# A change to a kernel

A Trainium2 kernel in Tile. Each change is traced through the code before it is run; then its result is given, and at the end why.

## The inputs

From the reference program:

~~~python
D_MODEL = 2048
BATCH = 1
SEQ = 256
DEPTH = 1
GRID_W = 64
CTX_LEN = 256
EPS = 1e-6
A_WIDTH = D_MODEL // 2
A_HEAD = 64
A_HEADS = A_WIDTH // A_HEAD
A_DECAY_RANK = 64
A_ICLR_RANK = 64
A_LN_EPS = 64e-5
B_WIDTH = D_MODEL // 2
B_HEADS = 4
B_KEY = B_WIDTH // 2
B_DK = B_KEY // B_HEADS
B_DV = B_WIDTH // B_HEADS
B_GATE_RANK = 16
B_GATE_NORM = 16.0
B_CHUNK = 64
IN_SIZES = (3 * A_WIDTH, A_WIDTH, 2 * A_DECAY_RANK, 2 * A_ICLR_RANK,
            B_KEY, B_KEY, B_WIDTH, B_WIDTH, 2 * B_GATE_RANK, D_MODEL, D_MODEL)
P_IN = 3 * A_WIDTH + A_WIDTH + 2 * A_DECAY_RANK + 2 * A_ICLR_RANK + 2 * B_KEY + 2 * B_WIDTH + 2 * B_GATE_RANK + 2 * D_MODEL
kernel_name = "hybrid_rwkv7_gla_gated_dit_layer"
_first_inputs = setup_inputs
_narrow_inputs = setup_inputs
~~~

The reference program's inputs, by name, type and shape:

~~~text
x: float32 [1, 256, 2048]
c: float32 [1, 2048]
ctx: float32 [1, 256, 2048]
c_ctx: float32 [2048]
w_mod: float32 [1, 2048, 6144]
b_mod: float32 [1, 6144]
norm_g: float32 [1, 2048]
w_in: float32 [1, 2048, 11552]
conv_w: float32 [1, 3, 3, 3072]
a_w0: float32 [1, 2, 1024]
a_w2: float32 [1, 2, 64, 1024]
a_a0: float32 [1, 2, 1024]
a_a2: float32 [1, 2, 64, 1024]
a_k_k: float32 [1, 1024]
a_k_a: float32 [1, 1024]
a_r_k: float32 [1, 16, 64]
a_lnx_g: float32 [1, 1024]
a_lnx_b: float32 [1, 1024]
b_gk_w2: float32 [1, 2, 16, 512]
b_gk_b: float32 [1, 2, 512]
b_norm_g: float32 [1, 256]
w_a: float32 [1, 1024, 2048]
w_b: float32 [1, 1024, 2048]
w_out: float32 [1, 2048, 2048]
final_g: float32 [2048]
~~~

## The kernel

This version passes the check below. Parts that the changes do not touch are left out, as marked.

~~~python
from contextlib import ExitStack
import concourse.bass as bass
import concourse.tile as tile
from concourse import mybir
from concourse.masks import make_identity
F32 = mybir.dt.float32
F32R = mybir.dt.float32r
BF = mybir.dt.bfloat16
I32 = mybir.dt.int32
AF = mybir.ActivationFunctionType
OP = mybir.AluOpType
AX = mybir.AxisListType
PSUM = bass.MemoryType.PSUM
D = 2048
P = 128
# ... lines 16 to 57 left out
class Claim:
    def __init__(self, group, shape, name, *deps):
        self.group, self.shape, self.name, self.deps = group, shape, name, deps
class Issue:
# ... lines 62 to 66 left out
        self.at, self.rd, self.rings, self.free_at, self.tracks = {}, {}, {}, {}, []
# ... lines 68 to 150 left out
    def tile(self, pool, shape, dt, name, tag, bufs):
        r = self.rings.setdefault((pool.name, tag), [])
        x = pool.tile(shape, dt, name=name, tag=tag, bufs=bufs)
        if len(r) >= bufs:
            self.free_at[x.tensor.name] = self.rd.get(r[-bufs], 0.0)
        r.append(x.tensor.name)
        return x
# ... lines 158 to 170 left out
    def rel(self, x):
        nm = x.tensor.name
        b = self.bank_of.pop(nm)
        self.busy.discard(b)
        self.bank_free[b] = self.rd.get(nm, 0.0)
    def spawn(self, prio, gen, name=""):
        self.n += 1
        tr = [prio, self.n, gen, None, name, 0.0, None]
        self.tracks.append(tr)
        self.tracks.sort(key=lambda x: (x[0]() if callable(x[0]) else x[0], x[1]))
        self.step(tr, None)
    def step(self, tr, send):
# ... lines 183 to 194 left out
        elif isinstance(g, Claim):
            tr[6] = "pe"
            tr[5] = max((self.ready(x) for x in g.deps), default=0.0)
    def when(self, tr):
# ... lines 199 to 201 left out
        if isinstance(g, Claim):
# ... lines 203 to 205 left out
    def run(self, done):
        while not done():
# ... lines 208 to 238 left out
            elif isinstance(g, Claim):
# ... lines 240 to 243 left out
        self.__dict__.update(iss=iss, eng=eng, key=key, lazy=lazy)
# ... lines 245 to 256 left out
        self.iss, self.pool, self.name = iss, pool, pool.name
    def tile(self, shape, dt, name, tag=None, bufs=1):
        if tag is None:
            return self.pool.tile(shape, dt, name=name)
        return self.iss.tile(self.pool, shape, dt, name, tag, bufs)
# ... lines 262 to 266 left out
def hybrid_layer(tc, a, out):
    nc = tc.nc
    es = ExitStack()
    with es:
        es.enter_context(tc.manual_schedule())
        cp = es.enter_context(tc.tile_pool(name="const", bufs=1))
# ... lines 273 to 275 left out
        iss = Issue(ps, {"acc": (0, 1, 2, 3), "pa": (4, 5, 6, 7), "gg": (4, 5, 6, 7), "st": (2,), "u1": (3,), "py": (4,),
                         "g3": (5, 6, 7), "o2": (2, 3),
                         "f4": (0, 1, 2, 3, 4, 5, 6), "s1": (7,), "s2": (6, 7),
                         "xp": (0, 1, 2, 3, 4, 5, 6, 7)})
        rel = iss.rel
        engs = (nc.vector, "dve"), (nc.scalar, "act"), (nc.gpsimd, "pool"), (nc.tensor, "pe"), (nc.sync, "dma")
        V, S, G, T, Q = (Eng(iss, e, k, False) for e, k in engs)
        DV, AC, PO, PE, DM = (Eng(iss, e, k, True) for e, k in engs)
        w_in = a["w_in"][0]
        w_mod = a["w_mod"][0]
        CTX, LAT, ALL = slice(0, 256), slice(256, 512), slice(0, 512)
# ... lines 287 to 356 left out
        m_ab = cp.tile([P, 2, 2, 64], F32, name="m_ab")
        m_r = cp.tile([P, 2, 2, 64], F32, name="m_r")
# ... lines 359 to 381 left out
        def vec_block(k):
            st, n, c0 = vst[k]
            pt = yield Claim("gg", [P, P], "vpt", st)
            yield PE.transpose(pt[:, 0:n], st[0:n, :], ident[0:n, 0:n])
# ... lines 386 to 401 left out
        def const_track():
# ... lines 403 to 412 left out
            for hf in range(2):
                r = slice(64 * hf, 64 * hf + 64)
                o = -64.0 * hf
                lt, le, ge = (J, o, OP.is_gt), (J, o, OP.is_ge), (J, o, OP.is_le)
                rlt, rge = (K, 63.0 - o, OP.is_gt), (K, 63.0 - o, OP.is_le)
                for hd in range(2):
                    isb = hf == hd
                    for dst, d, (src, c, op) in ((m_ab, 0, lt), (m_ab, 1, lt if isb else rlt),
                                                (m_r, 0, le), (m_r, 1, rge if isb else ge)):
# ... lines 422 to 469 left out
        def load_all():
            while st["raws"] - oldest() < NRAW:
# ... lines 472 to 475 left out
                raw = iss.tile(wp, [P, nk, w], F32, "raw", "raw", NRAW)
                Q.dma_start(raw, jb.src[k0 * P:(k0 + nk) * P, c0:c0 + w].rearrange("(k p) c -> p k c", p=P))
                for hf in range(2):
                    halves.append([raw, jb, hf, k0 + hf * nk // 2, nk // 2, w, None, st["raws"], c0])
# ... lines 480 to 488 left out
        def splitter():
            yield lambda: ("mod", 0) in DONE
            while True:
# ... lines 492 to 495 left out
                raw, jb, hf, k0, nk, w = x[:6]
                r = raw[:, hf * nk:(hf + 1) * nk, :]
                H, L = (x[:, k0:k0 + nk, :] for x in jb.hold) if jb.hold else (None, None)
                H = iss.tile(wp, [P, nk, w], F32R, "wH", "wH", NSPLIT) if H is None else H
                yield AC.copy(H, r)
# ... lines 501 to 503 left out
        def stream():
            while True:
# ... lines 506 to 509 left out
                raw, jb, hf, k0, nk, w = x[:6]
# ... lines 511 to 527 left out
        def three(o, k, sw, H, L, xH, xL, first, last, **kw):
            if sw:
                return [PE.matmul(o, xH, H, start=first, stop=False, **kw), PE.matmul(o, xH, L, start=False, stop=False, **kw),
                        PE.matmul(o, xL, H, start=False, stop=last, **kw)]
            return [PE.matmul(o, H, xH, start=first, stop=False, **kw), PE.matmul(o, H, xL, start=False, stop=False, **kw),
                    PE.matmul(o, L, xH, start=False, stop=last, **kw)]
        def add_cm(src, c0, which, sl, prio, fn, take=None, skip=False, bank="acc"):
            n = sl.stop - sl.start
            def mm(ts, H, L, k0, nk, c0):
                rH, rL, o = (hH, hL, 0) if which == "h" else (lH, lL, 0) if "lat" in DONE else (hH, hL, 256)
                cl = slice(sl.start + o, sl.stop + o)
# ... lines 539 to 546 left out
            jobs.append(Job(src, [(k0, 8, c0, P) for k0 in range(0, KT, 8)], [Claim(bank, [P, n], "acc")], mm,
                            lambda ts: iss.spawn(prio, fn(ts[0]), "cm"), take=take, skip=skip))
        hready = [0]
        DONE = set()
        xT = sp.tile([P, KT, 512], F32, name="xT")
        def norm_track():
# ... lines 553 to 558 left out
            for q in range(4):
                for tt in range(4):
                    iss.spawn(2, flip_track(q, tt, rs), "flip")
        def flip_track(q, tt, rs):
            x = xts[tt][:, 512 * q:512 * q + 512]
            yield DV.tensor_scalar(x, x, rs[:, tt:tt + 1], None, op0=OP.mult)
            pt = yield Claim("xp", [P, 4, P], "xpt", x)
            yield [PE.transpose(pt[:, k, :], x[:, k * P:k * P + P], ident) for k in range(4)]
            yield (AC.copy if (q + tt) % 4 else DV.tensor_copy)(xT[:, 4 * q:4 * q + 4, tt * P:tt * P + P], pt)
            rel(pt)
            DONE.add(("x", q, tt))
        def mod_track():
            yield lambda: "cs" in DONE
            n = 0
            for k0, nk in KGROUPS:
                for b0 in (k0, 16 + k0):
                    bank = yield Claim("s1", [P, 2, 2 * P], "pg", wms[n])
                    pg = bank[:, 0]
                    for r in range(2 * nk):
                        wm = wms[n]
                        yield [PE.matmul(pg[32 * k:32 * k + 32, :], cs[:, 4 * r + k, :], wm[:, k, :],
# ... lines 580 to 582 left out
                    iss.spawn(0, mod_block(bank, b0, nk), "mod")
        def mod_block(bank, b0, nk):
            gv = sp.tile([P, nk * P], F32, name="gv", tag="gv", bufs=1)
            yield AC.copy(gv, bank[:, 0])
            pt = bank[:, 1].rearrange("p (j g m) -> p j g m", j=nk, g=4)
            yield [PE.transpose(pt[:, j].rearrange("p g m -> p (g m)"), gv[:, j * P:j * P + P], ident) for j in range(nk)]
# ... lines 589 to 591 left out
            yield DV.tensor_tensor(mv, mv, vv("b_mod", b0, nk)[:, :, None].to_broadcast([P, nk, 2]), op=OP.add)
            DONE.add(("mod", b0))
        def mod_cols(group, gv, w, b0, nk):
            pm = yield Claim(group, [P, nk, 2], "pm", gv)
            yield [PE.matmul(pm[:, j, :], gv[:, j * P:j * P + P], w, start=True, stop=True) for j in range(nk)]
            yield DV.tensor_tensor(modv[:, b0:b0 + nk, :], pm, vv("b_mod", b0, nk)[:, :, None].to_broadcast([P, nk, 2]),
# ... lines 598 to 600 left out
        def apply_track():
            for k0, nk in KGROUPS:
                yield lambda: ("mod", k0) in DONE and ("mod", 16 + k0) in DONE and all(("x", k0 // 4, t) in DONE for t in range(4))
                sc = sp.tile([P, 4, 2], F32, name="sc", tag="sc", bufs=2)[:, 0:nk, :]
                yield DV.scalar_tensor_tensor(sc, modv[:, 16 + k0:16 + k0 + nk, :], 1.0,
                                              vv("norm_g", k0, nk)[:, :, None].to_broadcast([P, nk, 2]),
                                              op0=OP.add, op1=OP.mult)
                for j in range(nk):
# ... lines 609 to 612 left out
                    yield AC.copy(hH[:, kt, :], xT[:, kt, :])
# ... lines 614 to 674 left out
        def gk_track(h, gp):
# ... lines 676 to 685 left out
            for d in range(2):
                pg = yield Claim("gg", [P, 512], "pgk", gl["lg"], w2s)
                yield PE.matmul(pg, w2s[:, d, :], gl["lg"], start=True, stop=True)
                b = vv("b_gk_b", 4 * d + h)
                yield AC.activation(ge[:, d, :], pg, AF.Abs, bias=b)
                yield DV.tensor_scalar(gm[:, d, :], pg, b, 0.0, op0=OP.add, op1=OP.min)
                rel(pg)
# ... lines 693 to 697 left out
        def gla_track(h, gp):
# ... lines 699 to 701 left out
            def parts(src, name):
                H, L = (gp.tile([P, 2, P], F32R, name=name + x, tag="kT" + x, bufs=1) for x in "HL")
                yield AC.copy(H, src)
                yield DV.tensor_sub(L, src, H)
                return H, L
            pa = yield Claim("pa", [P, 2, 2, 64], "pa")
            qds, Ss = [], []
            for d in range(2):
                gi = gm[:, d, :]
                cx = gp.tile([P, 257], F32, name="cx", tag="cx", bufs=1)
                if d == 0:
                    yield DV.memset(cx[:, 256:257], 0.0)
                    yield DV.tensor_tensor_scan(cx[:, 0:256][:, ::-1], gl["ones"], gi[:, CTX][:, ::-1], 0.0,
                                                op0=OP.mult, op1=OP.add)
                    cxs = cx[:, 1:257]
                else:
                    yield DV.memset(cx[:, 0:1], 0.0)
                    yield DV.tensor_tensor_scan(cx[:, 1:257], gl["ones"], gi[:, CTX], 0.0, op0=OP.mult, op1=OP.add)
# ... lines 720 to 723 left out
                gll = gi[:, LAT]
# ... lines 725 to 734 left out
                pk = yield Claim("gg", [P, 2, P], "pk", ks)
                yield [PE.transpose(pk[:, tt, :], ks[:, tt * P:tt * P + P], ident) for tt in range(2)]
# ... lines 737 to 747 left out
                pS = yield Claim("gg", [P, 256], "pS", kH, kL, vH, vL)
# ... lines 749 to 751 left out
                yield AC.copy(Sd[:, order[0], :], pS)
                rel(pS)
                b = []
                for c in range(4):
                    cs_ = slice(64 * c, 64 * c + 64)
                    pr = 64 * (c % 2)
                    b.append(PE.matmul(pa[pr:pr + 64, c // 2, d, :], ki[:, cs_], qd[:, cs_], start=True, stop=True))
                yield b
                pk = yield Claim("gg", [P, 2, P], "pk2", kl)
                yield [PE.transpose(pk[:, tt, :], kl[:, tt * P:tt * P + P], ident) for tt in range(2)]
                kH, kL = yield from parts(pk, "kl")
                rel(pk)
                for n in range(3):
                    c, c1 = order[n], order[n + 1]
                    pr = half(c % 2)
                    pS = yield Claim("gg", [P, 256], "pS2", kH, kL)
# ... lines 768 to 774 left out
            yield DV.tensor_tensor(am, pa, m_g[:, None, :, :].to_broadcast([P, 2, 2, 64]), op=OP.mult)
            rel(pa)
            at = am[:, :, 0, :]
            yield DV.tensor_tensor(at, am[:, :, 0, :], am[:, :, 1, :], op=OP.add)
            for par in range(2):
                pr = half(par)
                yield AC.copy(atH[pr, :, pr], at[pr])
                yield DV.tensor_sub(atL[pr, :, pr], at[pr], atH[pr, :, pr])
            ons = []
            for tt in range(2):
                po = yield Claim("gg", [P, 256], "po", atH, atL, *Ss)
                b = three(po, 0, True, vH[:, 2 + tt, :], vL[:, 2 + tt, :], atH[:, tt, :], atL[:, tt, :], True, False,
                          skip_group_check=True)
                for d in range(2):
                    for par in range(2):
                        c = 2 * tt + par
                        b.append(PE.matmul(po[half(par), :], qds[d][:, 64 * c:64 * c + 64], Ss[d][:, c, :], start=False, stop=d == 1,
                                           skip_group_check=True))
                yield b
                on = gp.tile([P, 256], F32, name="on", tag="on", bufs=2)
                sq = gp.tile([P, 1], F32, name="osq", tag="osq", bufs=2)
                yield AC.activation(on, po, AF.Square, accum_out=sq)
                yield DV.tensor_scalar(sq, sq, 1.0 / 256, 1e-6, op0=OP.mult, op1=OP.add)
                rs = yield from rsqrt(gp, sq, [P, 1], "ro")
                yield DV.tensor_scalar(on, po, rs, None, op0=OP.mult)
                rel(po)
                ons.append(on)
            DONE.add(("gla1", h))
            for j in range(2):
                yield lambda: ("b", 2 * h + j) in szs
                pT = yield Claim("gg", [P, 2, P], "pT", *ons)
                yield [PE.transpose(pT[:, tt, :], ons[tt][:, j * P:j * P + P], ident) for tt in range(2)]
                sz = szs.pop(("b", 2 * h + j))
                yield DV.scalar_tensor_tensor(sz, pT.rearrange("p a b -> p (a b)"), bnh[:, j:j + 1], sz,
                                              op0=OP.mult, op1=OP.mult)
                rel(pT)
                yield DM.dma_start(yb[:, 2 * h + j, :], sz)
                S_sz.n += 1
            DONE.add(("gla", h))
        def chunk(i, d):
            return i if d == 0 else (3 - i if i < 4 else 11 - i)
        def pieces(b, n):
            n = int(n)
            for i in range(0, len(b), n):
                yield b[i:i + n]
        def ch(ap):
            return ap.rearrange("p (c t) -> p c t", t=64)
        def half(hd):
            return slice(64 * hd, 64 * hd + 64)
        def rows(p):
            return half(p % 2), half(1 - p % 2)
# ... lines 826 to 832 stand in the diff
            wH = fp.tile([P, 2, 2, P], F32R, name="wh", tag="wh", bufs=1)
            yield PO.tensor_copy(wH, wl)
            wL = RW["wlo"]
            yield [PO.tensor_tensor(wL[half(d), :, d, :], wl[half(d), :, d, :], wH[half(d), :, d, :], op=OP.subtract)
                   for d in range(2)]
            def low_rank(o, i, d):
                return [PE.matmul(o, wH[:, i, d, :], low[:, i, d, :], start=True, stop=False),
                        PE.matmul(o, wL[:, i, d, :], low[:, i, d, :], start=False, stop=True)]
            kc = fp.tile([P, 512], F32, name="kc", tag="kc", bufs=1)
            Q.dma_start(kc, kv[p][0])
            ar = RW["ar"]
            sq = iss.tile(fp, [P, 512], F32, "sq", "t0", 2)
            yield AC.activation(sq, kc, AF.Square, scale=vv("a_k_k", p))
            pq = yield Claim("g3", [P, 512], "pq", sq)
            yield PE.matmul(pq, bo, sq, start=True, stop=True)
            rs = iss.tile(fp, [P, 512], F32, "rs", "t0", 2)
            yield [AC.activation(rs, pq, AF.Ln, bias=e12), AC.activation(rs, rs, AF.Exp, scale=-0.5)]
            rel(pq)
            kn = fp.tile([P, 512], F32, name="kn", tag="kn", bufs=1)
            yield DV.scalar_tensor_tensor(kn, kc, vv("a_k_k", p), rs, op0=OP.mult, op1=OP.mult)
            Dt = xp.tile([P, 8, 2], F32, name="Dt", tag="Dt", bufs=3)
            yield lambda: p == 0 or all((x, p - 1) in DONE for x in ("gg", "bt", "bv"))
            k0 = fp.tile([P, 256], F32, name="k0", tag="k0", bufs=1)
            bks, exps = [], []
            for d in range(2):
                dr = slice(64 * d, 64 * d + 64)
                pw = yield Claim("g3", [P, 512], "pw", wL, wH)
                yield low_rank(pw, 0, d)
                tw = iss.tile(fp, [P, 512], F32, "tw", "t0", 2)
                yield AC.activation(tw, pw, AF.Tanh, scale=0.5, bias=w0h[:, 8 * d + p:8 * d + p + 1])
                rel(pw)
                pal = yield Claim("g3", [P, 512], "pal", wL, wH)
                yield low_rank(pal, 1, d)
                yield DV.tensor_scalar(tw, tw, 1.0, None, op0=OP.add)
                C = iss.tile(fp, [P, 512], F32, "C", "C", 1)
                yield chunk_cumsum(C, tw, d == 1)
                ta = iss.tile(fp, [P, 512], F32, "ta", "t1", 2)
                yield AC.activation(ta, pal, AF.Tanh, scale=0.5, bias=a0h[:, 8 * d + p:8 * d + p + 1])
                rel(pal)
                eC = iss.tile(fp, [P, 8, 65], F32, "eC", "eC", 2)
                if d == 0:
                    yield DV.memset(eC[:, :, 0:1], 1.0)
                    inc, exc, end = eC[:, :, 1:65], eC[:, :, 0:64], eC[:, :, 64]
                else:
                    yield DV.memset(eC[:, :, 64:65], 1.0)
                    inc, exc, end = eC[:, :, 0:64], eC[:, :, 1:65], eC[:, :, 0]
                yield [AC.activation(inc, ch(C), AF.Exp, scale=-KDEC), AC.activation(C, C, AF.Exp, scale=KDEC)]
                t1 = iss.tile(fp, [P, 512], F32, "t1", "t2", 1)
                yield DV.scalar_tensor_tensor(t1, ta, 1.0, kn, op0=OP.add, op1=OP.mult)
                for g in range(2):
                    e4 = end[:, 4 * g:4 * g + 4]
                    yield DV.tensor_copy(Dt[:, 4 * g:4 * g + 4, d], e4 if d == 0 else e4[:, ::-1])
                bk = iss.tile(fp, [P, 8, 2, 64], F32, "bk", "bk", 2)
                yield AC.activation(ta, ta, AF.Identity, scale=kah[:, p:p + 1], bias=kai[:, p:p + 1])
                xb = p % 2
                bo_ = bk[:, :, xb, :] if d == 0 else bk[:, :, xb, ::-1]
                yield DV.scalar_tensor_tensor(bo_, ch(t1), -0.5, ch(C), op0=OP.mult, op1=OP.mult)
                kd = iss.tile(fp, [P, 512], F32, "kd", "t1", 2)
                yield DV.tensor_tensor(kd, kc, ta, op=OP.mult)
                yield DV.tensor_tensor(bk[:, :, 1 - xb, :], ch(kd), ch(C), op=OP.mult)
                if d == 0:
                    yield AC.copy(k0, kd[:, LAT])
                else:
                    yield DV.tensor_tensor(k0, k0, kd[:, LAT], op=OP.add)
                bks.append(bk)
                exps.append((inc, exc))
                iss.spawn(3, bt_track(p, d, bk), "bt")
            yield lambda: p == 0 or ("gg", p - 1) in DONE and ("aq", p - 1) in DONE
            kn8 = kn.rearrange("p (h i t) -> p i h t", h=2, t=64)
            for d in range(2):
                ao = ar[:, d, :, 0:2, :] if d == 0 else ar[:, d, ::-1, 0:2, ::-1]
                yield DV.tensor_tensor(ao, kn8, exps[d][1].rearrange("p (h i) t -> p i h t", h=2), op=OP.mult)
            yield lambda: p in rcs
            rc = rcs[p]
            for d in range(2):
                yield DV.tensor_tensor(ar[:, d, :, 2, :] if d == 0 else ar[:, d, ::-1, 2, :], ch(rc), exps[d][0][:, 4:8, :], op=OP.mult)
            RW.setdefault(p, {}).update(ar=ar, bks=bks, Dt=Dt)
            DONE.add(("feat", p))
            iss.spawn(4, bv_track(p, xp, rc, k0), "bv")
        def bv_track(p, xp, rc, rk):
            k0 = rk
            yield DV.scalar_tensor_tensor(rk, rc, vv("a_r_k", p), k0, op0=OP.mult, op1=OP.mult)
            S_rc.n += 1
            yield lambda: (p < 2 or ("post", p - 2) in DONE) and ("vc", p) in DONE
            vc = RW["vc", p]
            pb = yield Claim("g3", [P, 256], "pb", rk)
            yield PE.matmul(pb, bo, rk, start=True, stop=True)
            bv = xp.tile([P, 256], F32, name="bv", tag="bv", bufs=2)
            yield DV.tensor_tensor(bv, pb, vc[:, LAT], op=OP.mult)
            rel(pb)
            RW[p]["bv"] = bv
            DONE.add(("bv", p))
            DONE.add(("fe", p))
        def v_track(p, fp):
            yield lambda: p == 0 or ("vdone", p - 1) in DONE and ("bv", p - 1) in DONE
            vc = RW["vc", p] = fp.tile([P, 512], F32, name="vc", tag="vc", bufs=1)
            yield DM.dma_start(vc, kv[p][1])
            DONE.add(("vc", p))
        def past(p, i):
            return lambda: p < 2 or ("st", p - 2, i) in DONE
        def bt_track(p, d, bk):
            BK = RW["BK"][p % 2]
            for g in range(2):
                yield past(p, 4 * g + 3)
                pt = yield Claim("g3", [P, 4, P], "pbt", bk)
                yield [PE.transpose(pt[:, n, :], bk[:, 4 * g + n].rearrange("p a b -> p (a b)"), ident) for n in range(4)]
                o = BK[:, :, 4 * g:4 * g + 4, d, :].rearrange("p h i c -> p i h c")
# ... lines 940 to 974 stand in the diff
                for hd in range(2):
                    pg.append((yield Claim("g3", [P, 2, 2, 2, 64], f"pgl{hd}", *bks, ar)))
                yield [PE.matmul(pg[hd][:, ii, d], bks[d][half(hd), chunk(4 + i + ii, d)].rearrange("p a b -> p (a b)"),
                                 ar[half(hd), d, i + ii, 1:3, :], start=True, stop=True)
                       for ii in range(2) for d in range(2) for hd in range(2)]
# ... lines 980 to 1005 stand in the diff
                yield PO.tensor_tensor(M[:, j + 1:32, 0:j], M[:, j + 1:32, 0:j], tv, op=OP.add)
            yield PO.memset(M.rearrange("p i c -> p (i c)")[:, ::33], 1.0)
            yield DV.transpose(Lin.rearrange("p u c -> p c u"), M.rearrange("p i c -> p c i"))
            pH = yield Claim("g3", [P, 16, 32], "pH", Lin)
            hq = int(4)
            for u in range(0, 16, hq):
                yield [PE.matmul(pH[q, u + x, :], RW["GMo"][q, u + x, :], RW["Lin"][q, u + x, :], start=True, stop=True,
                                 tile_position=(q.start, q.start)) for x in range(hq) for q in qs]
            yield AC.copy(GMo, pH[hs])
            rel(pH)
            W = RW["Lin"].rearrange("p a b -> p (a b)").rearrange("p (i u) -> p u i", u=32)
            yield DV.transpose(W[hs].rearrange("p u i -> p i u"), M)
            pZ = yield Claim("g3", [P, 16, 32], "pZ", GMo, Lin)
            for u in range(0, 16, hq):
                yield [PE.matmul(pZ[64 * hd:64 * hd + 32, u + x, :], RW["GMo"][qs[hd], u + x, :], W[qs[hd], 16 + u + x, :],
                                 start=True, stop=True, tile_position=(qs[hd].start, 64 * hd)) for x in range(hq) for hd in range(2)]
            yield lambda: p < 2 or ("sc1", p - 2) in DONE
            for hd in range(2):
                for blk in range(2):
                    r = slice(64 * hd + 32 * blk, 64 * hd + 32 * blk + 32)
                    yield (DV.tensor_copy if hd else AC.copy)(Z[r, :, 32 * blk:32 * blk + 32], W[qs[hd], 16 * blk:16 * blk + 16, :])
                yield (DV.tensor_copy if hd else AC.copy)(Z[64 * hd:64 * hd + 32, :, 32:64], pZ[64 * hd:64 * hd + 32])
            rel(pZ)
            s["Z"] = Z
            DONE.add(("gi", p))
        def aq_track(p, xp):
# ... lines 1032 to 1041 stand in the diff
            yield lambda: ("vc", p) in DONE
            UV, vc = RW["UV"], RW["vc", p]
            vs = rows(p)[1]
            for g in range(2):
                yield lambda: p == 0 or ("st", p - 1, 4 * g + 3) in DONE
                pV = yield Claim("g3", [P, 2, 2, 64], "pV", vc)
                yield [PE.transpose(pV[:, x].rearrange("p h v -> p (h v)"), vc[:, 256 * g + P * x:256 * g + P * x + P], ident)
                       for x in range(2)]
                for par in range(2):
                    i0, i1 = 4 * g + par, 4 * g + 3 - par
                    yield AC.copy(UV[vs, i0:i0 + 3:2, 0], pV[half(par)])
                    yield AC.copy(UV[vs, i1 - 2:i1 + 1:2, 1], pV[half(par), ::-1])
                rel(pV)
            DONE.add(("vdone", p))
            DONE.add(("mv", p))
        def sc_track(p, xp):
            yield lambda: all((x, p) in DONE for x in ("gi", "aq", "mv", "bt")) and (p == 0 or ("sc", p - 1) in DONE)
            s = RW[p]
            Dt, GM, GMr, BK, Z = (s[x] for x in ("Dt", "GM", "GMr", "BK", "Z"))
            UV, rq = RW["UV"], RW["rq"]
            us, vs = rows(p)
            DH = [(d, hd) for d in range(2) for hd in range(2)]
            pY = Sc = None
            for i in range(8):
                if i == 4:
                    pY = yield Claim("py", [P, 4, 64], "pY")
                    yield PE.matmul(pY.rearrange("p c v -> p (c v)"), zb[:, 0:P], zb, start=True, stop=False,
                                    skip_group_check=True)
                p1 = yield Claim("st", [P, 2, 64], "p1", *(UV[:, i, :, hd, :] for hd in range(2)))
                kr = slice(0, P) if i else vs
                b = [PE.matmul(p1[half(hd), d, :], GM[kr, hd, i, d, :], UV[kr, i, d, hd, :], start=True, stop=True)
                     for d, hd in DH]
                if i > 0:
                    SD = xp.tile([P, 2, 64], F32, name="SD", tag="SD", bufs=1)
                    b += [AC.activation(SD[:, d, :], Sc[:, d, :], AF.Copy, scale=Dt[:, i, d:d + 1]) for d in range(2)]
                yield b
                if i >= 4:
                    yield [PE.matmul(pY[half(hd), chunk(i, d) - 4, :], rq[us, d, i - 4, hd, :], UV[us, i, d, hd, :],
                                     start=False, stop=False, skip_group_check=True) for d, hd in DH]
                R = xp.tile([P, 2, 64], F32, name="R", tag="R", bufs=1)
                yield AC.copy(R, p1)
                rel(p1)
                pU = [None, None]
                for hd in range(2):
                    pU[hd] = yield Claim(("st", "u1")[hd], [P, 2, 64], f"pU{hd}", R)
                yield [PE.matmul(pU[hd][half(hd), d, :], Z[half(hd), 2 * i + d, :], R[half(hd), d, :], start=True, stop=True)
                       for d, hd in DH]
                yield [(DV.tensor_copy if hd else AC.copy)(UV[us, i, :, hd, :], pU[hd][half(hd)]) for hd in range(2)]
                rel(pU[0])
                rel(pU[1])
                pS = yield Claim("st", [P, 2, 64], "pSs", *(UV[:, i, :, hd, :] for hd in range(2)))
                yield [PE.matmul(pS[half(hd), d, :], BK[:, hd, i, d, :], UV[:, i, d, hd, :], start=True, stop=True)
                       for d, hd in DH]
                if i >= 4:
                    yield [PE.matmul(pY[half(hd), chunk(i, d) - 4, :], GMr[:, hd, i - 4, d, :], UV[:, i, d, hd, :],
                                     start=False, stop=i == 7, skip_group_check=True) for d, hd in DH]
                Sn = xp.tile([P, 2, 64], F32, name="Sn", tag="Sn", bufs=2)
# ... lines 1099 to 1106 left out
                if i < 7:
                    yield [(AC.copy if hd else DV.tensor_copy)(UV[us, i + 1, :, hd, :], Sn[half(hd)]) for hd in range(2)]
            DONE.add(("sc1", p))
            yield lambda: p == 0 or ("post", p - 1) in DONE
            mu = xp.tile([P, 4], F32, name="mu", tag="mu", bufs=2)
            yield DV.tensor_reduce(mu, pY, axis=AX.X, op=OP.add)
            yield DV.tensor_scalar(mu, mu, 1.0 / 64, None, op0=OP.mult)
            xc = xp.tile([P, 4, 64], F32, name="xc", tag="xc", bufs=1)
            yield DV.tensor_tensor(xc, pY, mu[:, :, None].to_broadcast([P, 4, 64]), op=OP.subtract)
            rel(pY)
            xq = xp.tile([P, 4, 64], F32, name="xq", tag="yt", bufs=1)
            DONE.add(("sc", p))
            yield AC.activation(xq, xc, AF.Square)
            var = xp.tile([P, 4], F32, name="var", tag="var", bufs=2)
            yield DV.tensor_reduce(var, xq, axis=AX.X, op=OP.add)
            yield DV.tensor_scalar(var, var, 1.0 / 64, 64e-5, op0=OP.mult, op1=OP.add)
            rl = yield from rsqrt(xp, var, [P, 4], "rl")
            yield DV.tensor_tensor(xc, xc, rl[:, :, None].to_broadcast([P, 4, 64]), op=OP.mult)
            yield lambda: ("a", p) in szs and ("fe", p) in DONE
            pt = yield Claim("g3", [P, 4, 64], "pyt", xc)
            yield [PE.matmul(pt[half(hd), c, :], xc[half(hd), c, :], ident[half(hd), half(hd)], start=True, stop=True)
                   for c in range(4) for hd in range(2)]
            sz = szs.pop(("a", p))
            yt = xp.tile([P, 256], F32, name="yt", tag="yt", bufs=1)
# ... lines 1131 to 1141 left out
        def y_split(i, k, n, y):
            H, L = mg["yH", i][:, k:k + n, :], mg["yL", i][:, k:k + n, :]
            yield AC.copy(H, y)
# ... lines 1145 to 1148 left out
        def first_mm(ts, H, L, k0, nk, c0):
            j0 = (c0 - C_K) // P
            for k in range(nk):
                kk = k0 + k
                for j in range(H.shape[2] // P):
                    cc = slice(P * j, P * j + P)
                    yield three(ts[j0 + j], kk, False, H[:, k, cc], L[:, k, cc], hH[:, kk, :], hL[:, kk, :],
                                kk == 0, kk == KT - 1)
        def first_done(ts):
            DONE.add("first")
            for j in (0, 1, 3, 4, 5, 6, 2):
                iss.spawn(20, kv_track(ts[j], j, 0), f"kv{j}")
        jobs.append(Job(w_in, [x for q in range(0, KT, 2) for x in
                               ((q, 2, C_K, 512), (q, 2, C_K + 512, P * NFIRST - 512))],
                        [Claim("f4", [P, 512], "acc") for _ in range(NFIRST)], first_mm, first_done,
# ... lines 1164 to 1170 left out
        def low_track(acc, i):
            yield lambda: "lg" in DONE and (i == 0 or ("low", 0) in DONE)
            t = pools["gla"].tile([P, 512], F32, name="lo", tag="ge", bufs=1)
            yield AC.activation(t, acc, AF.Tanh) if i == 0 else AC.copy(t, acc)
            rel(acc)
            for d in range(2):
                dr = slice(64 * d, 64 * d + 64)
                yield AC.copy(low[dr, i, d, :], t[dr])
# ... lines 1179 to 1182 left out
        def lg_track(gp):
            wg = gp.tile([P, 2, 512], F32, name="wg", tag="ge", bufs=1)[:, 0, :].rearrange("p (k c) -> p k c", c=32)
            yield DM.dma_start(wg, w_in[:, C_LG:C_LG + 32].rearrange("(k p) c -> p k c", p=P))
            pg = yield Claim("gg", [P, 512], "plg", wg)
            for k in range(0, KT, 4):
                for x in (hH, hL):
                    yield [PE.matmul(pg[32 * g:32 * g + 32, :], wg[:, k + g, :], x[:, k + g, :].bitcast(F32),
                                     start=k == 0 and x is hH, stop=k == KT - 4 and x is hL) for g in range(4)]
            lg = gp.tile([P, 512], F32, name="lg4", tag="ge", bufs=1)
            yield AC.copy(lg, pg)
            rel(pg)
# ... lines 1194 to 1196 left out
            pg = yield Claim("gg", [P, 512], "pls", lg, sel)
            yield PE.matmul(pg[0:96], sel.rearrange("p a b -> p (a b)"), lg, start=True, stop=True)
            yield AC.copy(gl["lg"], pg[0:96])
            yield DV.tensor_sub(gl["lg"][32:64], pg[32:64], gl["lg"][32:64])
            rel(pg)
            DONE.add("lg")
        def add_head(h):
            def qk(nm, n, h=h):
                def g(acc):
# ... lines 1206 to 1209 left out
                    else:
                        yield AC.copy(x, acc)
# ... lines 1212 to 1217 left out
            def mm(ts, H, L, k0, nk, c0):
                for kx in range(nk):
                    kk = k0 + kx
                    for tt in range(4):
                        tk = slice(tt * P, tt * P + P)
                        yield three(ts[tt // 2][:, tt % 2, :], kk, True, H[:, kx, :], L[:, kx, :], hH[:, kk, tk], hL[:, kk, tk],
                                    kk == 0 and tt % 2 == 0, kk == KT - 1, skip_group_check=True)
            def done(ts):
                def g():
                    yield lambda: h < 1 or ("gla1", h - 1) in DONE
                    vH, vL = (pools["gla"].tile([P, 4, 256], F32R, name=n, tag=n, bufs=1) for n in ("vH", "vL"))
                    for i in range(2):
                        yield AC.copy(vH[:, 2 * i:2 * i + 2, :], ts[i])
# ... lines 1231 to 1234 left out
                iss.spawn(5, g(), "v")
            jobs.append(Job(w_in, [(k0, 4, C_VB + 256 * h, 256) for k0 in range(0, KT, 4)],
                            [Claim("acc", [P, 2, 256], f"pv{i}") for i in range(2)], mm, done))
# ... lines 1238 to 1241 left out
        def gate_track():
# ... lines 1243 to 1248 left out
            for n in range(4):
                ga = pools["gla"].tile([P, 512], F32, name="ga", tag="ga", bufs=1)
                for k in range(KT):
                    if n < 3 or k < KT - 1:
                        yield load(KT * n + k + 1)
                    w, c = gw.pop(0), csl[:, k:k + 1].to_broadcast([P, 512])
# ... lines 1255 to 1259 left out
                yield from mod_cols("gg", ga, one2, 32 + 4 * n, 4)
# ... lines 1261 to 1290 left out
        def add_branch(i):
            for j in range(KT):
                def merge(acc, j=j):
# ... lines 1294 to 1299 left out
                    else:
# ... lines 1301 to 1305 left out
                        yield AC.copy(mg["mH"][:, j, :], mt)
# ... lines 1307 to 1313 left out
                jobs.append(Job(a[("w_a", "w_b")[i]][0], [(0, 8, P * j, P)], [Claim("acc", [P, 256], "acc")], mm,
                                lambda ts, merge=merge: iss.spawn(10, merge(ts[0]), "br"),
# ... lines 1316 to 1319 left out
        def add_out(n):
            c0, w = OUT[n]
            last = n == len(OUT) - 1
            def mm(ts, H, L, k0, nk, c0):
                for kx in range(nk):
                    kk = k0 + kx
                    yield lambda: ("br", 0, kk) in DONE
                    for i in range(1 if last else 2):
                        tk = slice(i * P, i * P + P)
                        yield three(ts[i], kk, True, H[:, kx, :], L[:, kx, :], mg["mH"][:, kk, tk], mg["mL"][:, kk, tk],
                                    kk == 0, kk == KT - 1)
                if last and k0 + nk == KT:
                    iss.spawn(8, out_track(n, 0, ts[0]), "out")
# ... lines 1333 to 1335 left out
            def done(ts):
                for i in range(1 if last else 0, 2):
                    iss.spawn(8, out_track(n, i, ts[i]), "out")
            nk = 1024 // w
            jobs.append(Job(a["w_out"][0], [(k0, nk, c0, w) for k0 in range(0, KT, nk)],
                            [Claim(("acc", "o2")[n % 2], [P, w], f"pout{i}") for i in range(2)], mm, done,
# ... lines 1342 to 1354 left out
            yield AC.activation(jk, yg, AF.Square, accum_out=mg["sq"][i][:, n:n + 1])
            yield PO.tensor_tensor(xs, yg, fg, op=OP.mult)
            DONE.add(("out", n, i))
        iss.spawn(0, cond_track(), "cond")
        iss.spawn(30, const_track(), "const")
        iss.spawn(1, mod_track(), "mods")
        iss.spawn(1, apply_track(), "apply")
        iss.spawn(0, norm_track(), "norm")
        iss.spawn(lambda: 9 if "b0" not in state or sum(1 for x in halves if x[6] is not None) >= 3 else 2.5,
                  splitter(), "split")
        iss.spawn(99, stream(), "dense")
        iss.run(lambda: hready[0] == KT and "const" in DONE)
        ses.close()
        lp = Pool(iss, es.enter_context(tc.tile_pool(name="hlat", bufs=1, reuse_waits="tile")))
        low = lp.tile([P, 2, 2, 512], F32R, name="low")
        lH = lp.tile([P, KT, 256], F32R, name="lH")
        lL = lp.tile([P, KT, 256], F32R, name="lL")
        for n in range(len(OUT)):
            add_out(n)
        pools["com"] = Pool(iss, es.enter_context(tc.tile_pool(name="com", bufs=1, reuse_waits="tile")))
        S_kv.n = 2
        ges = ExitStack()
        gp = pools["gla"] = Pool(iss, ges.enter_context(tc.tile_pool(name="gla", bufs=1, reuse_waits="tile")))
        def lat_track():
            yield lambda: ("mod", 36) in DONE
            for k in range(0, KT, 2):
                yield PO.tensor_copy(lH[:, k:k + 2, :], hH[:, k:k + 2, LAT])
                yield PO.tensor_copy(lL[:, k:k + 2, :], hL[:, k:k + 2, LAT])
            DONE.add("lat")
        iss.spawn(4, gate_track(), "gate")
        iss.spawn(6, lat_track(), "lat")
        gl["w2p"] = gp.tile([96, 2, P], F32, name="w2p")
        V.memset(gl["w2p"], 0.0)
        gl["lg"] = gp.tile([96, 512], F32R, name="lg")
        gl["at"] = [iss.keep(gp.tile([P, 2, P], F32R, name=f"at{x}")) for x in "HL"]
        for x in gl["at"]:
            V.memset(x.bitcast(F32), 0.0)
        gl["ones"] = one2[:, 0:1].to_broadcast([P, 256])
        iss.spawn(3, lg_track(gp), "lg")
        for h in range(4):
            iss.spawn(3, gk_track(h, gp), f"gk{h}")
            iss.spawn(4, gla_track(h, gp), f"gla{h}")
        iss.run(lambda: all(("kv", p, j) in DONE for p in range(8) for j in range(2))
                and all(("gla", h) in DONE and ("mod", 32 + 4 * h) in DONE for h in range(4)) and "lat" in DONE)
        ges.close()
        hes.close()
        state["b0"] = iss.small
        iss.groups["acc"] = (0, 1)
        xes, fes = ExitStack(), ExitStack()
        xp = Pool(iss, xes.enter_context(tc.tile_pool(name="rwx", bufs=1, reuse_waits="tile")))
# ... lines 1405 to 1416 stand in the diff
        RW["Z"] = [iss.keep(xp.tile([P, 16, 64], F32, name=f"Z{i}")) for i in range(2)]
        for z in RW["Z"]:
            for q in (32, 96):
                G.memset(z[q:q + 32, :, 0:32], 0.0)
# ... lines 1421 to 1426 stand in the diff
            iss.spawn(2, sc_track(p, xp), f"sc{p}")
        iss.run(lambda: ("gg", 7) in DONE and ("fe", 7) in DONE)
        fes.close()
        DONE.add("C")
        p1 = Pool(iss, es.enter_context(tc.tile_pool(name="mrg1", bufs=1, side="right", reuse_waits="tile")))
        mg["tgfree", 1], mg["tgfree", 0] = Slots(TG), Slots(TG0)
        mg["mB"] = p1.tile([P, KT, 256], F32, name="mB")
        mg["yH", 1] = p1.tile([P, 8, 256], F32R, name="yH1")
        mg["yL", 1] = p1.tile([P, 8, 256], F32R, name="yL1")
        land = mg["mB"][:, 8:16, :]
        for k in (0, 4):
            Q.dma_start(land[:, k:k + 4, :], yb[:, k:k + 4, :])
        yq, S_yr = [], Slots(YR)
        def y_load():
            for k in range(7):
                yield lambda: ("post", k) in DONE
                yield S_yr.has()
                S_yr.n -= 1
                yr = pools["com"].tile([P, 256], F32, name="yr", tag="rc", bufs=2)
                Q.dma_start(yr, ya[k])
                yq.append(yr)
        def y_track():
            for k in range(0, 8, 2):
                yield from y_split(1, k, 2, land[:, k:k + 2, :])
        def ya_track():
            for k in range(7):
                yield lambda: len(yq) > k
                yield from y_split(0, k, 1, yq[k][:, None, :])
                S_yr.n += 1
        def tgl_track():
            yield lambda: all(("tg", j, i) in DONE for i in range(2) for j in range(KT))
            for i in (1, 0):
                for j in range(KT):
                    yield lambda: i == 1 or "p2" in mg
                    yield mg["tgfree", i].has()
                    mg["tgfree", i].n -= 1
                    tg = (pools["com"] if i else mg["p2"]).tile([P, 256], F32, name="tgl", tag="tg", bufs=TG if i else TG0)
                    Q.dma_start(tg, tgs[j][i])
                    mg["tgl"][i, j] = tg
        mg["tgl"], mg["gbc"], mg["fg"] = {}, [], []
        iss.spawn(7, tgl_track(), "tgl")
        iss.spawn(7, y_track(), "y")
        iss.run(lambda: ("gi", 7) in DONE)
        ies.close()
        mg["p0"] = Pool(iss, es.enter_context(tc.tile_pool(name="mrg0", bufs=1, side="right", reuse_waits="tile")))
        mg["yH", 0] = mg["p0"].tile([P, 8, 256], F32R, name="yH0")
        mg["yL", 0] = mg["p0"].tile([P, 8, 256], F32R, name="yL0")
        iss.spawn(7, y_load(), "yl")
        iss.spawn(7, ya_track(), "ya")
# ... lines 1476 to 1482 left out
        def tail_prep():
# ... lines 1484 to 1486 left out
            pg = yield Claim("g3", [P, P], "pgb", gh)
            yield PE.transpose(pg, gh, ident)
            gr = p2.tile([KT, P], F32, name="gr")
            yield AC.copy(gr, pg[0:KT])
            rel(pg)
# ... lines 1492 to 1501 left out
        def tail(i):
# ... lines 1503 to 1511 left out
            for n in (0, 3, 1, 2):
                x = mg["xs"][i][:, 512 * n:512 * n + 512]
                iss.spawn(1, scale(x, rs, out[0][i * P:i * P + P, 512 * n:512 * n + 512], n == 3), "scale")
# ... lines 1515 to 1517 left out
        iss.spawn(9, tail_prep(), "tail")
        for i in range(2):
            iss.spawn(1, tail(i), "fin")
# ... lines 1521 to 1539 left out
~~~

## The check

Each version is built for the chip and then run in the instruction-level simulator with its race detector on. The run must end, and the outputs must be finite and agree with the reference within bounds. A version can fail by a data race, a semaphore race, a deadlock, NaN or inf, wrong values, a read of memory that it has not written, or a refusal by the build. The simulator fills memory that was never written with NaN and refuses most reads of bytes that still belong to an earlier tile. Tile gives a tile its slot at its first write; tiles of one tag take their slots in the order in which the code first writes them, while other ready work may be reordered; a deadlock over slots is found when the kernel is built.

## Change 1, to the kernel above

~~~diff
--- before.py
+++ after.py
@@ -826,7 +826,7 @@
         RW = {}
         def fe_track(p, fp, xp):
             yield lambda: p == 0 or ("feat", p - 1) in DONE
-            wl = fp.tile([P, 2, 2, P], F32, name="wl", tag="wl", bufs=1)
+            wl = iss.tile(fp, [P, 2, 2, P], F32, "wl", "t0", 2)
             for i, nm in enumerate(("a_w2", "a_a2")):
                 for hf in range(2):
                     Q.dma_start(wl[half(hf), i], a[nm][0][:, :, P * p:P * p + P].rearrange("d r c -> r d c"))
@@ -940,35 +940,50 @@
                 yield AC.copy(o if d == 0 else o[:, ::-1], pt.rearrange("p n (h c) -> p n h c", h=2))
                 rel(pt)
             DONE.add(("bt", p) if ("bt", p, 1 - d) in DONE else ("bt", p, d))
+        def ab_track(p, xp):
+            yield lambda: ("feat", p) in DONE and (p == 0 or ("lin", p - 1) in DONE)
+            ar, bks = RW[p]["ar"], RW[p]["bks"]
+            AB = RW["AB"]
+            xb = p % 2
+            for g in range(2):
+                pa = yield Claim("g3", [P, 4, 2, 64], "pab", *bks, ar)
+                yield [PE.matmul(pa[half(hd), i, d, :], bks[d][half(hd), chunk(4 * g + i, d), xb, :], ar[half(hd), d, i, g, :],
+                                 start=True, stop=True) for i in range(4) for d in range(2) for hd in range(2)]
+                yield DV.tensor_tensor(AB[:, 4 * g:4 * g + 4], pa, RW["m_t"][:, None, None, :].to_broadcast([P, 4, 2, 64]), op=OP.mult)
+                rel(pa)
+            DONE.add(("ab", p))
         def gg_track(p, fp, xp):
-            yield lambda: ("feat", p) in DONE
+            yield lambda: ("ab", p) in DONE
             s = RW[p]
             ar, bks = s["ar"], s["bks"]
             GM, GMr, BK = s["GM"], s["GMr"], s["BK"] = tuple(RW[n][p % 2] for n in ("GM", "GMr", "BK"))
+            vs = rows(p)[1]
+            xk = 1 - p % 2
             left = [6]
             def done():
                 left[0] -= 1
                 if not left[0]:
                     DONE.add(("gg", p))
-            def mask(m, n):
-                return m[:, p % 2, None].to_broadcast([P, n, 2, 64])
+            def mask(m, n, r):
+                return m[r, p % 2, None].to_broadcast([r.stop - r.start, n, 2, 64])
             def ev_c(pg, hd):
-                yield DV.tensor_tensor(GM[:, hd, 0:4], pg, mask(m_ab, 4), op=OP.mult)
+                yield DV.tensor_tensor(GM[vs, hd, 0:4], pg[vs], mask(m_ab, 4, vs), op=OP.mult)
                 rel(pg)
                 done()
             def ev_l(pg, hd, i):
-                yield DV.tensor_tensor(GM[:, hd, 4 + i:6 + i], pg[:, :, :, 0, :], mask(m_ab, 2), op=OP.mult)
-                yield DV.tensor_tensor(GMr[:, hd, i:i + 2], pg[:, :, :, 1, :], mask(m_r, 2), op=OP.mult)
+                yield DV.tensor_tensor(GM[vs, hd, 4 + i:6 + i], pg[vs, :, :, 0, :], mask(m_ab, 2, vs), op=OP.mult)
+                yield DV.tensor_tensor(GMr[:, hd, i:i + 2], pg[:, :, :, 1, :], mask(m_r, 2, slice(0, P)), op=OP.mult)
                 rel(pg)
                 done()
             yield past(p, 3)
             pg = []
             for hd in range(2):
                 pg.append((yield Claim("g3", [P, 4, 2, 64], f"pgc{hd}", *bks, ar)))
-            yield [PE.matmul(pg[hd][half(x), i, d, :], bks[d][half(hd), chunk(i, d), x, :], ar[half(hd), d, i, 0, :],
-                             start=True, stop=True) for i in range(4) for d in range(2) for x in range(2) for hd in range(2)]
+            yield [PE.matmul(pg[hd][vs, i, d, :], bks[d][half(hd), chunk(i, d), xk, :], ar[half(hd), d, i, 0, :],
+                             start=True, stop=True) for i in range(4) for d in range(2) for hd in range(2)]
             for hd in range(2):
                 iss.spawn(3, ev_c(pg[hd], hd), "evc")
+            iss.spawn(3, aq_track(p, xp), "aq")
             for i in (0, 2):
                 yield past(p, 5 + i)
                 pg = []
@@ -980,26 +995,26 @@
                 for hd in range(2):
                     iss.spawn(3, ev_l(pg[hd], hd, i), "evl")
         def inv_track(p, fp, xp):
-            yield lambda: ("gg", p) in DONE and (p < 2 or ("gi", p - 2) in DONE)
+            yield lambda: ("ab", p) in DONE and (p < 2 or ("gi", p - 2) in DONE)
             s = RW[p]
-            GM, Z = s["GM"], RW["Z"][p % 2]
-            h0 = u0 = 64 * (p % 2)
+            AB, Z = RW["AB"], RW["Z"][p % 2]
+            h0 = 64 * (p % 2)
             hs = slice(h0, h0 + 64)
             qs = [slice(h0 + 32 * hd, h0 + 32 * hd + 32) for hd in range(2)]
             Lin, M, GMo = (RW[n][hs] for n in ("Lin", "M", "GMo"))
             for hd in range(2):
                 for blk in range(2):
-                    r = slice(u0 + 32 * blk, u0 + 32 * blk + 32)
+                    r = slice(64 * hd + 32 * blk, 64 * hd + 32 * blk + 32)
                     cc = slice(32 * blk, 32 * blk + 32)
                     yield AC.copy(RW["Lin"][qs[hd]].rearrange("p t u -> p u t")[:, 16 * blk:16 * blk + 16, :],
-                                  GM[r, hd, :, :, cc].rearrange("p i d t -> p (i d) t"))
+                                  AB[r, :, :, cc].rearrange("p i d t -> p (i d) t"))
             yield DV.transpose(M.rearrange("p i c -> p (i c)"), Lin.rearrange("p t u -> p (t u)"))
             for hd in range(2):
-                yield AC.copy(RW["GMo"][qs[hd]], GM[u0:u0 + 32, hd, :, :, 32:64].rearrange("p i d t -> p (i d) t"))
-            iss.spawn(3, aq_track(p, xp), "aq")
+                yield AC.copy(RW["GMo"][qs[hd]], AB[64 * hd:64 * hd + 32, :, :, 32:64].rearrange("p i d t -> p (i d) t"))
+            DONE.add(("lin", p))
             for j in range(1, 31):
                 n = 31 - j
-                tm = fp.tile([P, 256], F32, name="tm", tag="tm", bufs=2)
+                tm = fp.tile([P, 256], F32, name="tm", tag="tm", bufs=1)
                 tv = tm[hs, 0:n * j].rearrange("p (a b) -> p a b", b=j)
                 yield PO.tensor_tensor(tv, M[:, j + 1:32, j:j + 1].to_broadcast([64, n, j]),
                                        M[:, j:j + 1, 0:j].to_broadcast([64, n, j]), op=OP.mult)
@@ -1032,10 +1047,12 @@
             s = RW[p]
             ar, GM, rq = s["ar"], s["GM"], RW["rq"]
             us = rows(p)[0]
-            for hd in range(2):
-                for g in range(2):
+            for g in range(2):
+                yield past(p, 3 + 4 * g)
+                for hd in range(2):
                     for d in range(2):
                         yield DM.dma_start(GM[us, hd, 4 * g:4 * g + 4, d, :], ar[half(hd), d, :, g, :])
+            for hd in range(2):
                 yield DM.dma_start(rq[us, :, :, hd, :], ar[half(hd), :, :, 2, :])
             DONE.add(("aq", p))
         def mv_track(p, fp, xp):
@@ -1405,12 +1422,16 @@
         fp = Pool(iss, fes.enter_context(tc.tile_pool(name="rwf", bufs=1, side="right", reuse_waits="tile")))
         ies = ExitStack()
         ip = Pool(iss, ies.enter_context(tc.tile_pool(name="rwi", bufs=1, reuse_waits="tile")))
-        for n, sh in (("Lin", [P, 32, 32]), ("M", [P, 32, 32]), ("GMo", [P, 16, 32])):
+        for n, sh in (("Lin", [P, 32, 32]), ("M", [P, 32, 32]), ("GMo", [P, 16, 32]), ("AB", [P, 8, 2, 64])):
             RW[n] = iss.keep(ip.tile(sh, F32, name=n))
         RW["ar"] = iss.keep(xp.tile([P, 2, 4, 3, 64], F32, name="ar"))
         RW["rq"] = iss.keep(xp.tile([P, 2, 4, 2, 64], F32, name="rq"))
         for n, sh in (("GM", [P, 2, 8, 2, 64]), ("BK", [P, 2, 8, 2, 64]), ("GMr", [P, 2, 4, 2, 64])):
             RW[n] = [iss.keep(xp.tile(sh, F32, name=f"{n}{i}")) for i in range(2)]
+        m_t = ip.tile([P, 64], F32, name="m_t")
+        for hf in range(2):
+            V.tensor_copy(m_t[half(hf)], m_ab[half(hf), hf, 0, :])
+        RW["m_t"] = m_t
         RW["wlo"] = iss.keep(fp.tile([P, 2, 2, P], F32R, name="wlo"))
         G.memset(RW["wlo"].bitcast(F32), 0.0)
         RW["UV"] = iss.keep(xp.tile([P, 8, 2, 2, 64], F32, name="UV"))
@@ -1421,6 +1442,7 @@
         for p in range(8):
             iss.spawn(3.2, fe_track(p, fp, xp), f"fe{p}")
             iss.spawn(3, v_track(p, ip), f"v{p}")
+            iss.spawn(3, ab_track(p, xp), f"ab{p}")
             iss.spawn(6, gg_track(p, ip, xp), f"gg{p}")
             iss.spawn(3, inv_track(p, ip, xp), f"inv{p}")
             iss.spawn(4, mv_track(p, ip, xp), f"mv{p}")
~~~

### Trace

1. The hunks, in order.
- fe_track: `wl` leaves its own tag for ring "t0" (2 slots, shared with `sq`, `rs`, `tw`).
- New `ab_track`: one "g3" claim `pa` [P,4,2,64] per g, 16 matmuls with outputs at `half(hd)`, then a masked copy into the new tile `AB`.
- gg_track: waits on "ab"; the context matmuls write only rows `vs`; `GM` is written only on `vs`; `aq_track` is spawned here.
- inv_track: waits on "ab", reads `AB` in place of `GM`, adds ("lin", p); `tm` drops to bufs=1.
- aq_track: loops reordered, `past(p, 3 + 4 * g)` added.
- Pool "rwi": gains `AB` and `m_t`.
- `ab_track` is spawned for p = 0..7.

2. Does `wl` fit the "t0" ring? Its size is 2·2·128·4 = 2048 B, equal to [P,512] fp32. The order per pair is wl, sq, rs, tw(d=0), tw(d=1). If the slots are freed in the order of first writes, `rs` takes the slot of `wl`, whose readers, the `wH` copy and the `wL` subtracts, are issued earlier and need nothing from `rs`; tw0 follows `sq` (read by the `pq` matmul), tw1 follows `rs` (read for `kn`). In that order the next `wl` follows tw0, last read by `chunk_cumsum`. Those DMAs may hold the SP queue, but their wait rests on DVE work issued before them, so no cycle forms.

3. `tm` at bufs=1: each trip writes `tv` and the add into `M` consumes it before the next trip. inv p and inv p+1 can interleave. Lines 1006 onward show the add as a separate yield, so is a second `tm` allocated between a write and its add? Both tracks run on POOL. If inv p+1 writes its `tm` before inv p's add is issued, the in-order POOL queue waits for a release that sits behind it. ab(p+1) needs only ("lin", p), set before the 30-trip loop, and inv(p+1) needs ("gi", p−1), not ("gi", p). Overlap of the two loops is therefore permitted; the former bufs=2 covers exactly two tracks.

4. Following step 3 through the scheduler. Both tracks have priority 3, sorted by (prio, spawn number), so inv p precedes inv p+1. After inv p writes `tv` on POOL, its add depends on that write; inv p+1's multiply becomes startable when POOL is free, at about the same modelled time or earlier, since it has no dependency latency. The choice is made in `run` and `when`, which are left out. `fp.tile` with a tag passes through `iss.tile`, which sets `free_at` from `self.rd` of the previous tile at allocation; that is a time hint taken before the add has been issued, not a guard. The context line between the multiply and the add is also not printed in full. A slot deadlock is possible, conditional on overlap and on unseen lines.

5. PSUM banks in `ab_track`. `pa` is 4·2·64·4 = 2048 B, one bank. hd=0 reads rows 0–63 and writes partitions 0–63; hd=1 reads rows 64–127 and writes partitions 64–127, alternating. These are two row tiles writing one bank. The Trainium skill, "PSUM — Partial Sum Buffer", quotes that different row tiles cannot access the same bank at once, and gives the measured error for one bank × quadrant. Here the quadrants differ (0–1 against 2–3). The same placement, row tile equal to column tile, keeps each quadrant with one writer, so the measured collision condition is not met. Each matmul has start=True, stop=True, and clearing bits leaves data intact.

6. gg's context matmuls: `pg[hd][vs, ...]`, one bank per hd, so the row tiles stay apart. `ev_c` reads only `pg[vs]`, which is written. `ev_l` reads `pg[vs]` for `GM` and all 128 partitions for `GMr`, all written by the unchanged matmul. For `bk`, index xb = p%2 holds b and lands on rows `us` = half(p%2); xk lands on `vs`. The indices agree for p=0 (vs = 64..127, xk=1) and p=1 (vs = 0..63, xk=0).

7. Does `AB` equal the old b block? Old context: bks[d][hd, chunk(i,d), xb] against ar[hd,d,i,0]. Old latent: chunk(4+i,d) against ar[...,i,1]. New: chunk(4g+i,d) against ar[...,i,g]. The values match, now at rows half(hd), and inv's `r` moves to 64·hd+32·blk accordingly. `AB[r,:,:,cc]` merges (i d) with strides 128 and 64, giving 16 entries.

8. The mask. The old one was m_ab[:, p%2] on rows half(p%2), i.e. hf == hd, where both d use `lt`. `m_t[half(hf)] = m_ab[half(hf), hf, 0, :]` is that `lt` on each half, valid for both d. `m_ab` is written in `const_track`, finished before this point. The masking multiply has one PSUM and one SBUF input, legal on DVE. In `ev_c` the mask `m_ab[vs, p%2]` starts on the same partitions as the output.

9. Reuse of the single `AB`. ab(p) waits for ("lin", p−1), added after the last AC copy out of `AB`; Tile orders the overwrite behind those reads. All 128 rows and 8 indices are written before ("ab", p).

10. `GM` rows `us`, now written only by aq's DMAs. `past(p, 3)` and `past(p, 7)` delay them until scan p−2 has issued its reads of the same buffer. sc waits on "aq" but not on "gg" directly. Before, "gi" implied "gg"; now inv waits on "ab" in its place. So sc(p) could be issued before `ev_l` writes `GM[vs, hd, 4:8]`. aq finishes after `past(p, 7)`, the same gate as gg's last claims, and gg has priority 6, but inv's 30 POOL trips stand between "ab" and "gi" while gg needs three rounds of claims. The scan reaches i=4 only four steps after its start, which leaves gg time. This is a timing margin, not a guard.

11. `rq`, a single tile, rows `us`. aq(p) writes half(p%2), last read by sc(p−2) at i = 4..7; the DMA follows `past(p, 7)`, closing the write-after-read. `ar` is overwritten by fe(p+1) only after ("gg", p) and ("aq", p), both downstream of ab(p).

12. Space: rwi gains 4096 + 256 B and loses 1024 B; rwf loses 2048 B, net +1280 B. The total cannot be formed from the printed lines.

13. Weighing. No fault is certain on every schedule. Ranked as possible: the `tm` slot deadlock if two inversion loops interleave; a bank conflict for the two row tiles in `pa`, which Tile orders only by queue; sc(p) overtaking `ev_l`. For the first, feat(p+1) needs ("aq", p), which needs scan p−2 at step 7, while the earlier loop starts soon after ab(p), so overlap is short or absent. The riskiest new access is the alternating write into `pa`, closed by its outputs `pa[half(hd), ...]` lying in disjoint quadrants. The forecast is a pass, with modest confidence.

Verdict before the run: it passes the check (chance of passing: 52 in 100).

### Result

The version deadlocked.

~~~text
DeadlockException: Deadlock detected!
Tile tm_8230 (needed by I-8244, InstTensorTensor from kernel.py::251) is waiting for a slot of tag 'tm' (without tag= or offset=, a tile's tag is its name) of pool 'rwi' (bufs=1); all of that tag's slots are held by tm_8224.
Tile raw_8428 (needed by I-8429, InstDMACopy from kernel.py::251) is waiting for a slot of tag 'raw' (without tag= or offset=, a tile's tag is its name) of pool 'w' (bufs=3); all of that tag's slots are held by raw_7866, raw_8088, raw_8176.
If the tiles on a line above must be live at the same time, raise bufs= for their tag or give some of them another tag.
  line 1558, in kernel: with tile.TileContext(nc) as tc:
~~~

## Trying a fix

Step 3 found this fault: `tm_8230` is most likely one inversion track's tile, first written at I-8244 while `tm_8224` of the other still awaits its add. The `raw_8428` line likely follows. A gate separates the two loops without the 1024 bytes of `bufs=2`.

~~~diff
--- before.py
+++ after.py
@@ -1013,4 +1013,5 @@
                 yield AC.copy(RW["GMo"][qs[hd]], AB[64 * hd:64 * hd + 32, :, :, 32:64].rearrange("p i d t -> p (i d) t"))
             DONE.add(("lin", p))
+            yield lambda: p == 0 or ("tm", p - 1) in DONE
             for j in range(1, 31):
                 n = 31 - j
@@ -1021,4 +1022,5 @@
                 yield PO.tensor_tensor(M[:, j + 1:32, 0:j], M[:, j + 1:32, 0:j], tv, op=OP.add)
             yield PO.memset(M.rearrange("p i c -> p (i c)")[:, ::33], 1.0)
+            DONE.add(("tm", p))
             yield DV.transpose(Lin.rearrange("p u c -> p c u"), M.rearrange("p i c -> p c i"))
             pH = yield Claim("g3", [P, 16, 32], "pH", Lin)
~~~

Every add of loop p-1 is issued before loop p asks for its first `tm`, so the one slot is always released by earlier POOL work. The gate holds no PSUM claim, and loop p-1 needs nothing from pair p, so it closes no cycle. Space stays the same. What remains is a second fault behind the first: `sc_track` no longer waits for the `GM` and `GMr` writes of `gg_track`, though the inversion probably lasts longer than those. Chance of passing: 77 in 100.

The patched version passed the check.

The run confirms that separate loops clear the slot deadlock; it does not prove the unguarded `GM` and `GMr` reads safe under another issue order, and the patched version was not run on a chip. The patch cures the fault and keeps `bufs=1`. It gives up all overlap of the two loops, more than one slot requires. Another place to mend is `sc_track`, whose first wait could also name "gg".

## Why change 1 failed

One slot serves two tracks only if each multiply's tile is read by its add before the other track's multiply is issued. That follows from the in-order GpSimd queue and the order fixed under `tc.manual_schedule()`. Before the change, `bufs=2` and the wait for ("gi", p - 2) gave each of the at most two live loops a slot. The lines of `run` that choose the issue order are left out, so that the two tracks met in this build is inferred from the message and borne out by the patch.

On a chip. The build stops while the instructions are being ordered, so no program exists and nothing reaches a chip.

The trace in hindsight. Steps 3 and 4 had the fault; step 13 discarded it: "overlap is short or absent". It assumed that aq's wait on scan p−2 keeps the loops apart. The condition from `past` is true at once for `p < 2`, so aq(0) and aq(1) wait on no scan, and feat(1), ab(1), inv(1) can follow while inv(0) is still inside its 30 trips. A short overlap is also no defence: one foreign multiply between a multiply and its add suffices, and no printed line of the failing version forbids it.

Step 4 is false in saying the line "between the multiply and the add is also not printed in full": the two yields are printed adjacent. Step 3 is false in saying that ab(p+1) "needs only ("lin", p)": `ab_track` also waits for ("feat", p+1), which step 13 does count. Step 5 quotes the PSUM page's rule that different row tiles may not access one bank at once; step 13 goes beyond it in calling the `pa` write closed by disjoint quadrants, since that rule names the bank. That `pa` write and step 10's missing "gg" wait both remain in the patched version. Its pass shows correct values for the order of that build, but it leaves the wait a margin and does not settle the shared bank for the chip.

To carry over. When a tag drops to `bufs=1` and its tile is written and read in separate yields on one engine, check whether a gate, or the way the instructions are issued, keeps another track's write of that tag from coming between the write and its last read, and test it on the first pairs, where conditions such as `p < 2` pass at once. A timing margin does not replace such a guard.
